# A change to a kernel

A Trainium2 kernel in Tile. Each change is traced through the code before it is run; then its result is given, and at the end why.

## The inputs

From the reference program:

~~~python
D_MODEL = 1024
BATCH = 1
SEQ = 2048
DEPTH = 1
DEC_BATCH = 8
DEC_SEQ = 4
PAST_LEN = 8192
PAGE_SIZE = 128
ATTN_WIDTH = D_MODEL // 2
SSM_WIDTH = D_MODEL - ATTN_WIDTH
HEAD_DIM = 64
N_HEADS = ATTN_WIDTH // HEAD_DIM
N_KV_HEADS = 2
GQA_GROUP = N_HEADS // N_KV_HEADS
KV_WIDTH = N_KV_HEADS * HEAD_DIM
WINDOW = 128
BLOCK = WINDOW
GROUP_CH = 16
N_GROUPS = SSM_WIDTH // GROUP_CH
STATE = 64
IN_WIDTH = ATTN_WIDTH + 2 * KV_WIDTH + SSM_WIDTH
D_FF = 2688
CONV_W = 3
EPS = 1e-5
DT_MIN = 1e-3
DT_MAX = 1e-1
MASK_VALUE = -1e30
kernel_name = "hymba_swa_s5_convffn_step"
_first_inputs = setup_inputs
_narrow_inputs = setup_inputs
~~~

The reference program's inputs, by name, type and shape:

~~~text
x_prompt: float32 [1, 2048, 1024]
x_sample: float32 [8, 4, 1024]
cache_k_win: float32 [1, 8, 128, 2, 64]
cache_v_win: float32 [1, 8, 128, 2, 64]
state_ssm_re: float32 [1, 8, 32, 64]
state_ssm_im: float32 [1, 8, 32, 64]
state_conv: float32 [1, 8, 2, 5376]
norm_mix: float32 [1, 1024]
w_in: float32 [1, 1024, 1280]
sinks: float32 [1, 8]
lam_re: float32 [1, 32, 64]
lam_im: float32 [1, 32, 64]
log_step: float32 [1, 32]
b_re: float32 [1, 32, 64, 16]
b_im: float32 [1, 32, 64, 16]
c_re: float32 [1, 32, 16, 64]
c_im: float32 [1, 32, 16, 64]
d_skip: float32 [1, 512]
w_glu: float32 [1, 512, 512]
b_glu: float32 [1, 512]
g_attn: float32 [1, 512]
g_ssm: float32 [1, 512]
w_out: float32 [1, 1024, 1024]
norm_ffn: float32 [1, 1024]
w_up: float32 [1, 1024, 5376]
conv_w: float32 [1, 3, 5376]
conv_b: float32 [1, 5376]
w_down: float32 [1, 2688, 1024]
norm_final: float32 [1024]
~~~

## The kernel

This version passes the check below. Parts that the changes do not touch are left out, as marked.

~~~python
import math
from contextlib import ExitStack
import numpy as np
import concourse.bass as bass
import concourse.tile as tile
from concourse import mybir
F32 = mybir.dt.float32
F32R = mybir.dt.float32r
BF16 = mybir.dt.bfloat16
AF = mybir.ActivationFunctionType
ALU = mybir.AluOpType
AX = mybir.AxisListType
PSUM = bass.MemoryType.PSUM
DRAM = bass.MemoryType.DRAM
P = 128
D = 1024
SEQ = 2048
DB = 8
DS = 4
NSMP = DB * DS
TOK = SEQ + NSMP
KD = D // P
DFF = 2688
NF = DFF // P
NG = 32
NPAIR = NG // 2
NC = SEQ // 8
CU = NC + 2 * DB
# ... lines 29 to 31 left out
KS = NC + NSMP
MAGIC = 1.5 * 2.0**23
TILES = [(0, 288)] + [(288 + 256 * i, 256) for i in range(7)]
TILESF = [(0, 316, NSMP)] + [(348 + 346 * i, 346, 0) for i in range(4)] + [(1732, 348, 0)]
FGROUPS = [(0, 1), (2, 3), (4, 5)]
NM = 352
# ... lines 38 to 45 stand in the diff
    hi = math.ldexp(round(m * 2**bits) / 2**bits, e)
    return hi, value - hi
class Ctx:
    pass
def split(nc, hi, lo, src, hi_eng, lo_eng):
    if hi_eng is nc.scalar:
        nc.scalar.copy(hi, src)
    else:
        hi_eng.tensor_copy(hi, src)
    lo_eng.tensor_tensor(lo, src, hi.bitcast(F32), ALU.subtract)
def mm3(nc, ps, w, x, first, last):
    nc.tensor.matmul(ps, w[0], x[0], start=first, stop=False)
    nc.tensor.matmul(ps, w[0], x[1], start=False, stop=False)
    nc.tensor.matmul(ps, w[1], x[0], start=False, stop=last)
def rstd(c, pool, ps_pool, pstag, ss, n, ones, nm):
    nc = c.nc
    ps = ps_pool.tile([P, 512], F32, tag=pstag, name=f"st_{nm}")
    nc.tensor.matmul(ps[:, :n], ones, ss, start=True, stop=True)
    ln = pool.tile([P, n], F32, tag="ln", name=f"ln_{nm}")
    nc.scalar.activation(ln, ps[:, :n], AF.Ln, bias=c.eps)
    r0 = pool.tile([P, n], F32, tag="r0", name=f"r0_{nm}")
    nc.scalar.activation(r0, ln, AF.Exp, scale=-0.5)
    t = pool.tile([P, n], F32, tag="rt", name=f"t_{nm}")
    nc.vector.scalar_tensor_tensor(t, ps[:, :n], EPS, r0, ALU.add, ALU.mult)
    nc.vector.scalar_tensor_tensor(t, t, -0.5, r0, ALU.mult, ALU.mult)
    r = pool.tile([P, n], F32, tag="rs", name=f"rs_{nm}", bufs=2)
    nc.vector.scalar_tensor_tensor(r, t, 1.5, r0, ALU.add, ALU.mult)
    return r
def sumsq(c, pool, xs, n, nm, eng=None):
    nc = c.nc
    ss = pool.tile([P, n], F32, tag="ss", name=f"ss_{nm}", bufs=2)
    nc.scalar.activation(ss, xs[0], AF.Square)
    for k, x in enumerate(xs[1:]):
        sq = pool.tile([P, n], F32, tag="sq", name=f"sq_{nm}_{k}", bufs=3)
        nc.scalar.activation(sq, x, AF.Square)
        (eng or nc.vector).tensor_tensor(ss, ss, sq, ALU.add)
    return ss
def load_split_w(c, pool, raw_pool, src, nk, cols, nm, lo_eng=None, hi_eng=None):
    nc = c.nc
    v = src.rearrange("(k p) n -> p k n", p=P)
    out = {}
    for m in cols:
        hi = pool.tile([P, nk, P], F32R, tag=f"{nm}h{m}", name=f"{nm}h{m}")
        lo = pool.tile([P, nk, P], F32R, tag=f"{nm}l{m}", name=f"{nm}l{m}")
        raw = raw_pool.tile([P, nk, P], F32, tag="wraw", name=f"{nm}raw{m}")
        nc.sync.dma_start(raw, v[:, :, m * P : m * P + P])
        split(nc, hi, lo, raw, hi_eng or nc.scalar, lo_eng or nc.gpsimd)
        out[m] = (hi, lo)
    return out
def fexp(c, pool, x, n, nm):
# ... lines 96 to 107 left out
    for i in range(6, 0, -1):
        v.scalar_tensor_tensor(q, q, 1.0 / math.factorial(i), f, ALU.add, ALU.mult)
    out = pool.tile([P, n], F32, tag=f"fe_o{nm}", name=f"o_{nm}")
# ... lines 111 to 117 stand in the diff
    t4 = pool.tile([P] + shape, F32, tag="cm4", name=f"c4_{nm}")
    v.tensor_tensor(t1, ar, br, ALU.mult)
    v.tensor_tensor(t2, ai, bi, ALU.mult)
    v.tensor_tensor(t3, ar, bi, ALU.mult)
    v.tensor_tensor(t4, ai, br, ALU.mult)
# ... lines 123 to 129 stand in the diff
    v.tensor_tensor(t2, i, i, ALU.mult)
    v.tensor_tensor(t1, t1, t2, ALU.add)
    v.tensor_scalar(t1, t1, -0.5, 1.5, ALU.mult, ALU.add)
    v.tensor_tensor(r, r, t1, ALU.mult)
    v.tensor_tensor(i, i, t1, ALU.mult)
def phase_powers(c, pool, tr, ti, wr, wi, nm):
# ... lines 136 to 140 left out
    for lo, n in ((1, 1), (2, 2), (4, 4), (8, 7)):
        b = (P, NPAIR, n)
        cmul(c, pool, tr[:, :, lo + 1 : lo + 1 + n] if lo > 1 else tr[:, :, 2:3],
             ti[:, :, lo + 1 : lo + 1 + n] if lo > 1 else ti[:, :, 2:3],
             tr[:, :, 1 : 1 + n], ti[:, :, 1 : 1 + n],
             tr[:, :, lo : lo + 1].broadcast_to(b), ti[:, :, lo : lo + 1].broadcast_to(b),
             [NPAIR, n], f"{nm}{lo}")
    renorm(c, pool, tr, ti, [NPAIR, 16], nm)
def sincos(c, pool, th, n):
# ... lines 150 to 154 left out
    c1, rest = _split_const(math.pi / 2, 10)
# ... lines 156 to 185 left out
def s5_params(c, keep, pool):
# ... lines 187 to 190 left out
    lre, lim, lst = prm[:, 0, :], prm[:, 1, :], prm[:, 2, :]
# ... lines 192 to 217 left out
    nr, t1, t2, den, fr, fi = f
    v.tensor_scalar(nr, pr[:, g, 1], -1.0, None, ALU.add)
    ni = pi[:, g, 1]
    v.tensor_tensor(t1, lre[:, g], lre[:, g], ALU.mult)
    v.tensor_tensor(t2, lim[:, g], lim[:, g], ALU.mult)
    v.tensor_tensor(den, t1, t2, ALU.add)
    v.reciprocal(den, den)
    v.tensor_tensor(t1, nr, lre[:, g], ALU.mult)
    v.tensor_tensor(t2, ni, lim[:, g], ALU.mult)
    v.tensor_tensor(fr, t1, t2, ALU.add)
    v.tensor_tensor(fr, fr, den, ALU.mult)
    v.tensor_tensor(t1, ni, lre[:, g], ALU.mult)
    v.tensor_tensor(t2, nr, lim[:, g], ALU.mult)
    v.tensor_tensor(fi, t1, t2, ALU.subtract)
    v.tensor_tensor(fi, fi, den, ALU.mult)
    nsfr = pool.tile([P, NG], F32, tag="nsfr", name="nsfr")
    nsfi = pool.tile([P, NG], F32, tag="nsfi", name="nsfi")
    v.tensor_scalar(nsfr, fr, c.sgn, -1.0, ALU.mult, ALU.mult)
    v.tensor_scalar(nsfi, fi, c.sgn, -1.0, ALU.mult, ALU.mult)
    b1, b2 = (pool.tile([P, NG, 16], F32, tag=f"b{i}", name=f"b{i}") for i in range(2))
# ... lines 238 to 254 stand in the diff
    nc.sync.dma_start(c.dsk, a["dskip"])
    q = slice(NG, N)
    r8 = keep.tile([P, NPAIR], F32, tag="r8", name="r8")
# ... lines 258 to 261 left out
    def squared(wr, wi, nm):
        orr = pool.tile([P, NPAIR], F32, tag=f"w{nm}r", name=f"w{nm}r")
        oi = pool.tile([P, NPAIR], F32, tag=f"w{nm}i", name=f"w{nm}i")
        cmul(c, pool, orr, oi, wr, wi, wr, wi, [NPAIR], f"w{nm}")
        renorm(c, pool, orr, oi, [NPAIR], f"w{nm}")
# ... lines 267 to 270 left out
    c.fine = [keep.tile([P, NPAIR, 16], F32, tag=f"fine{i}", name=f"fine{i}") for i in range(2)]
    c.coarse = [keep.tile([P, NPAIR, 16], F32, tag=f"coarse{i}", name=f"coarse{i}") for i in range(2)]
    phase_powers(c, pool, *c.fine, *w, "fi")
    w = squared(c.fine[0][:, :, 8], c.fine[1][:, :, 8], "s16")
    phase_powers(c, pool, *c.coarse, *w, "co")
    h0 = pool.tile([P, 2, NPAIR, DB], F32, tag="h0p", name="h0p")
    nc.sync.dma_start(h0, a["h0pair"])
    c.h4 = [keep.tile([P, NPAIR, DB], F32, tag=f"h4{i}", name=f"h4{i}") for i in range(2)]
    sh = (P, NPAIR, DB)
    cmul(c, pool, c.h4[0], c.h4[1], h0[:, 0], h0[:, 1],
         pr[:, q, 4:5].broadcast_to(sh), pi[:, q, 4:5].broadcast_to(sh), [NPAIR, DB], "h4")
    c.h0s = keep.tile([P, NG, DB], F32, tag="h0s", name="h0s")
    nc.sync.dma_start(c.h0s, a["h0st"])
    c.fin = [keep.tile([P, NPAIR, 1 + DB], F32, tag=f"fin{i}", name=f"fin{i}") for i in range(2)]
def s5_pair(c, pool, ps, gp, uscr, yscr):
    nc, v, gq = c.nc, c.nc.vector, c.nc.gpsimd
    gs = slice(2 * gp, 2 * gp + 2)
    nm = f"s{gp}"
    u = pool.tile([P, 2, CU], F32, tag="u", name=f"u_{nm}", bufs=2)
    nc.sync.dma_start(u, uscr[gs].rearrange("g p c -> p g c"))
    cl = pool.tile([P, 2, 9, 16], F32, tag="cl", name=f"cl_{nm}", bufs=2)
    ct = pool.tile([P, 2, 9, 16], F32, tag="a3", name=f"ct_{nm}")
    vv = pool.tile([P, 2, 8, 16], F32, tag="vv", name=f"vv_{nm}")
    for g in range(2):
        G = 2 * gp + g
        pw = lambda x, n: x[:, G, 0:n].unsqueeze(2).broadcast_to((P, n, 16))
        hb = lambda x, n: x[:, G, :].unsqueeze(1).broadcast_to((P, n, 16))
        v.tensor_tensor(vv[:, g], pw(c.prv[0], 8), hb(c.bb1, 8), ALU.mult)
        v.tensor_tensor(ct[:, g, 0:8], pw(c.prv[1], 8), hb(c.bb2, 8), ALU.mult)
    v.tensor_tensor(vv, vv, ct[:, :, 0:8], ALU.add)
    for g in range(2):
        G = 2 * gp + g
        pw = lambda x, n: x[:, G, 0:n].unsqueeze(2).broadcast_to((P, n, 16))
        hb = lambda x, n: x[:, G, :].unsqueeze(1).broadcast_to((P, n, 16))
        v.tensor_tensor(cl[:, g], pw(c.pr, 9), hb(c.sc1, 9), ALU.mult)
        v.tensor_tensor(ct[:, g], pw(c.pi, 9), hb(c.c2, 9), ALU.mult)
# ... lines 307 to 327 stand in the diff
        nc.tensor.transpose(pk[:, g * P : g * P + P], vv[:, g].rearrange("p s h -> p (s h)"), c.ident)
    for g in range(2):
        nc.tensor.matmul(pk[:, 256 + g * P : 256 + g * P + P], brep[:, g].rearrange("p s h -> p (s h)"),
# ... lines 331 to 333 left out
    for g in range(2):
        v.scalar_tensor_tensor(wk[:, 2 + g, 0:16], c.dmask, c.dsk[:, 2 * gp + g : 2 * gp + g + 1],
                               pk[:, 256 + g * P : 256 + g * P + 16], ALU.mult, ALU.add)
    tp = pool.tile([P, 2, P], F32, tag="tp", name=f"tp_{nm}", bufs=2)
    gq.memset(tp, 0.0)
    for s in range(8):
# ... lines 340 to 345 stand in the diff
        for g in range(2):
            nc.tensor.matmul(pt[64 * g : 64 * g + 64, 0:CU], wk[:, g, 64 * i : 64 * i + 64], u[:, g, :],
                             start=True, stop=True)
    a1 = pool.tile([P, NC], F32, tag="a1", name=f"a1_{nm}")
    a2 = pool.tile([P, NC], F32, tag="a2", name=f"a2_{nm}")
    a3 = pool.tile([P, 288], F32, tag="a3", name=f"a3_{nm}")[:, 0:NC]
    a4 = pool.tile([P, NC], F32, tag="a4", name=f"a4_{nm}")
    v.tensor_tensor(a1, pre[:, 0:NC], erf, ALU.mult)
    v.tensor_tensor(a2, pim[:, 0:NC], eif, ALU.mult)
    v.tensor_tensor(a3, pim[:, 0:NC], erf, ALU.mult)
    v.tensor_tensor(a4, pre[:, 0:NC], eif, ALU.mult)
    gq.tensor_tensor(a1, a1, a2, ALU.add)
    gq.tensor_tensor(a3, a3, a4, ALU.subtract)
    for i, pt in enumerate((pre, pim)):
        v.tensor_tensor(c.fin[i][:, gp, 1 : 1 + DB], c.h4[i][:, gp, :], pt[:, CY:CU], ALU.add)
    zr = pool.tile([P, NC], F32, tag="zr", name=f"zr_{nm}")
    zi = pool.tile([P, NC], F32, tag="zi", name=f"zi_{nm}")
    rb = c.r8[:, gp : gp + 1].broadcast_to((P, NC))
    v.tensor_tensor_scan(zr, rb, a1, 0.0, ALU.mult, ALU.add)
    v.tensor_tensor_scan(zi, rb, a3, 0.0, ALU.mult, ALU.add)
    v.tensor_tensor(a1, zr, erf, ALU.mult)
    v.tensor_tensor(a2, zi, eif, ALU.mult)
    v.tensor_tensor(a3, zr, eif, ALU.mult)
    v.tensor_tensor(a4, zi, erf, ALU.mult)
# ... lines 370 to 383 left out
        py = ps.tile([P, 512], F32, tag="w", name=f"py_{nm}_{g}")
# ... lines 385 to 404 left out
def attention_block(c, pool, ps, b, qhl, kpad, vprev, vcur, ascr):
    nc, v = c.nc, c.nc.vector
    kb = qb = (b % 2) * P
    ss, pts = [], {}
    for kv in range(2):
        nm = f"b{b}_{kv}"
# ... lines 411 to 414 left out
        for hh in range(2):
            pt = ps.tile([P, 512], F32, tag="sc", name=f"sc_{nm}_{hh}")
# ... lines 417 to 421 left out
            for h2 in range(2):
                j = 2 * hh + h2
                lo = P if b == 0 else 0
                v.tensor_tensor_reduce(s[:, j, lo:256], pt[:, 256 * h2 + lo : 256 * h2 + 256],
                                       c.bias[:, 4 * kv + j, lo:256], 1.0, c.sink[:, 4 * kv + j : 4 * kv + j + 1],
                                       ALU.add, ALU.max, m[:, j : j + 1])
        softmax(c, pool, s, m, 4, c.sink[:, 4 * kv : 4 * kv + 4], nm)
        ss.append(s)
        yield 1.4
    for kv in range(2):
        nm = f"b{b}_{kv}"
        for ch in range(2):
            tp = ps.tile([P, 512], F32, tag="w", name=f"tp_{nm}_{ch}")
            for j in range(4):
                nc.tensor.transpose(tp[:, P * j : P * j + P], ss[kv][:, j, P * ch : P * ch + P], c.ident)
            pT = pool.tile([P, 512], F32, tag="pT", name=f"pT_{nm}_{ch}", bufs=4)
            if ch == 0:
                nc.scalar.copy(pT, tp)
            else:
                v.tensor_copy(pT, tp)
            pts[kv, ch] = pT
        yield 0.9
    o_ps = ps.tile([P, 512], F32, tag="w", name=f"o_{b}")
    for ch, vt in ((0, vprev), (1, vcur)):
        for kv in range(2):
            nc.tensor.matmul(o_ps[64 * kv : 64 * kv + 64, :], vt[:, 64 * kv : 64 * kv + 64], pts[kv, ch],
                             start=(ch == 0), stop=(ch == 1))
    o = pool.tile([P, 4, P], F32, tag="o", name=f"osb_{b}", bufs=1)
# ... lines 450 to 456 stand in the diff
    v.tensor_copy(kc[:, :, 256:KS], kf.unsqueeze(1).broadcast_to((P, 4, NSMP)))
    vc = pool.tile([P, DB, P], F32, tag="vc", name="vc")
    nc.sync.dma_start(vc, a["cache_v"])
    bias = pool.tile([P, 2, KS], F32, tag="sbias", name="sbias")
# ... lines 461 to 466 stand in the diff
    v.tensor_copy(vn, vtp[0:NSMP, 0:P])
    s = pool.tile([P, 2, KS], F32, tag="ssc", name="ssc")
    m = pool.tile([P, 2], F32, tag="sm", name="sm")
    for kv in range(2):
        pt = ps.tile([P, 512], F32, tag="sc", name=f"ssc_{kv}")
        r = slice(64 * kv, 64 * kv + 64)
        for pr in range(4):
            nc.tensor.matmul(pt[32 * pr : 32 * pr + 32, 0:KS], qs[r, pr].rearrange("p j t -> p (j t)"), kc[r, pr, :],
                             start=True, stop=True, tile_position=(64 * kv, 32 * pr))
        v.tensor_tensor_reduce(s[:, kv, :], pt[:, 0:KS], bias[:, kv, :], 1.0, sink[:, kv : kv + 1],
                               ALU.add, ALU.max, m[:, kv : kv + 1])
    softmax(c, pool, s, m, 2, sink, "smp")
    yield 2.2
    pts = []
    for kv in range(2):
        tp = ps.tile([P, 512], F32, tag="w", name=f"tps_{kv}")
        for ch in range(2):
            nc.tensor.transpose(tp[:, P * ch : P * ch + P], s[:, kv, P * ch : P * ch + P], c.ident)
        nc.tensor.transpose(tp[0:NSMP, 256:384], s[:, kv, 256:KS], c.ident)
        pT = pool.tile([P, 2, P], F32, tag=f"spT{kv}", name=f"spT_{kv}")
        v.tensor_copy(pT, tp[:, 0:256].rearrange("p (c q) -> p c q", c=2))
        pN = pool.tile([NSMP, P], F32, tag=f"spN{kv}", name=f"spN_{kv}")
        v.tensor_copy(pN, tp[0:NSMP, 256:384])
        pts.append((pT, pN))
    yield 0.8
    o_ps = ps.tile([P, 512], F32, tag="w", name="o_s")
    for kv in range(2):
# ... lines 494 to 496 left out
        for pr in range(4):
            for b2 in range(2):
                nc.tensor.matmul(o_ps[r, 32 * pr : 32 * pr + 32], vc[:, 2 * pr + b2, r], pT[:, b2, 32 * pr : 32 * pr + 32],
                                 start=False, stop=(pr == 3 and b2 == 1))
    o = pool.tile([P, 4, 4, 8], F32, tag="so", name="so")
    nc.scalar.copy(o.rearrange("p j r t -> p r j t"), o_ps[:, 0:P].rearrange("p (r j t) -> p r j t", r=4, j=4))
    nc.sync.dma_start(ascr[:, 0:4, 0:NSMP], o.rearrange("p j r t -> p j (r t)"))
    yield 4.0
def scaled_split(c, pool, xtiles, g, n, nm, bufs):
    nc = c.nc
    out = []
    for k in range(len(xtiles)):
        x = xtiles[k]
        hi = pool.tile([P, n], F32R, tag="hhi", name=f"hh_{nm}_{k}", bufs=bufs)
        lo = pool.tile([P, n], F32R, tag="hlo", name=f"hl_{nm}_{k}", bufs=bufs)
        nc.scalar.activation(hi, x, AF.Copy, scale=g[:, k : k + 1])
        nc.vector.scalar_tensor_tensor(lo, x, g[:, k : k + 1], hi.bitcast(F32), ALU.mult, ALU.subtract)
        out.append((hi, lo))
    return out
def body(tc, a):
    nc = tc.nc
    c = Ctx()
    c.nc, c.tc, c.a = nc, tc, a
# ... lines 520 to 527 stand in the diff
    with ExitStack() as top:
        top.enter_context(tc.manual_schedule(engines={mybir.EngineType.PE}))
        dram = top.enter_context(tc.tile_pool(name="scr", bufs=1, space=DRAM))
        uscr = dram.tile([NG, P, CU], F32, tag="uscr", name="uscr")
        yscr = dram.tile([NG, P, CY], F32, tag="yscr", name="yscr")
        mscr = dram.tile([P, KD, TOK], F32, tag="mscr", name="mscr")
        x2scr = dram.tile([P, KD, TOK], F32, tag="x2scr", name="x2scr")
        h2scr = dram.tile([P, KD, TOK], F32, tag="h2scr", name="h2scr")
        rscr = dram.tile([1, TOK], F32, tag="rscr", name="rscr")
        cst = top.enter_context(tc.tile_pool(name="cst", bufs=1, side="left"))
        vec = cst.tile([P, 3 * KD + 12], F32, tag="vec", name="vec")
        nc.sync.dma_start(vec, a["vec"])
        g_mix, g_ffn, g_fin = vec[:, 0:8], vec[:, 8:16], vec[:, 16:24]
        g_attn, g_ssm, b_glu = vec[:, 24:28], vec[:, 28:32], vec[:, 32:36]
        g_mrg = vec[:, 24:32]
        ones = {}
        for dim in (1024, 512):
            ones[dim] = cst.tile([P, P], F32, tag=f"ones{dim}", name=f"ones{dim}")
            nc.vector.memset(ones[dim], 1.0 / dim)
        c.eps = cst.tile([P, 1], F32, tag="eps", name="eps")
        nc.vector.memset(c.eps, EPS)
        nc.scalar.preload_act_table_set("natural_log_exp_and_others")
        xTv = a["xT"].rearrange("(k p) t -> p k t", p=P)
# ... lines 551 to 556 stand in the diff
        pst, pst_close = psum("p1st", 2)
        def load_x(t0, n, nm):
            xs = []
            for k in range(0, KD, 2):
                x = xh.tile([P, 2, n], F32, tag="x", name=f"x{nm}_{k}", bufs=4)
# ... lines 562 to 574 stand in the diff
        c.ident = cst.tile([P, P], F32, tag="ident", name="ident")
        nc.sync.dma_start(c.ident, a["ident"])
        c.sgn = cst.tile([P, 1], F32, tag="sgn", name="sgn")
# ... lines 578 to 580 left out
        for m in range(4):
            nc.gpsimd.memset(uperm[m][:, 4:8, NC:CY], 0.0)
            nc.gpsimd.memset(uperm[m][:, 0:4, CY:CU], 0.0)
        for it, (t0, n) in enumerate(TILES):
            hl, ss = nxt
            if it + 1 < len(TILES):
                nxt = prep1(it + 1)
            pts = []
            for m in range(4):
                pt = ps.tile([P, 512], F32, tag="pj", name=f"u_{it}_{m}")
                for k in range(KD):
                    mm3(nc, pt[:, :n], [w[:, k, :] for w in wu[m]], hl[k], k == 0, k == KD - 1)
                pts.append(pt)
                if m == 1:
                    r = rstd(c, p1, pst, "st", ss, n, ones[1024], f"p1_{it}")
                    nc.sync.dma_start(rscr[:, t0 : t0 + n], r[0:1, :])
            ns = NSMP if it == 0 else 0
            c0 = (t0 + ns - NSMP) // 8
            for m, pt in enumerate(pts):
                nc.vector.tensor_tensor(uperm[m][:, :, c0 : c0 + 32].rearrange("p s c -> p c s"),
                                        pt[:, ns:n].rearrange("p (c s) -> p c s", s=8),
                                        r[:, ns:n].rearrange("p (c s) -> p c s", s=8), ALU.mult)
                if ns:
                    for dst in (uperm[m][:, 0:4, NC:CY], uperm[m][:, 4:8, CY:CU]):
                        nc.vector.tensor_tensor(dst.rearrange("p t b -> p b t"),
                                                pt[:, 0:ns].rearrange("p (b t) -> p b t", t=4),
                                                r[:, 0:ns].rearrange("p (b t) -> p b t", t=4), ALU.mult)
            if it == 4:
                wq.update(load_split_w(c, wqp, raw, a["w_qkv"], KD, (4, 5, 0), "wq"))
            if it == S5AT:
                tmp, tmp_close = pool("s5tmp", "left")
                s5_params(c, keep, tmp)
                tmp_close()
        def prep2(it):
            t0, n = TILES[it]
            xs = load_x(t0, n, f"2_{it}")
            r = xh.tile([P, n], F32, tag="r", name=f"r2_{it}", bufs=2)
            nc.sync.dma_start(r, rscr[:, t0 : t0 + n].broadcast_to((P, n)))
            return scaled_split(c, xh, xs, g_mix, n, f"p2_{it}", 16), r
        nxt = prep2(0)
        for m in range(4):
            for g in range(8):
                nc.sync.dma_start(uscr[8 * m + g].rearrange("(s h) c -> h s c", h=16), uperm[m][16 * g : 16 * g + 16])
        pst_close()
# ... lines 625 to 630 stand in the diff
        wqb, wqb_close = pool("wqb", "left")
        psj, psj_close = psum("p2ps", 2)
        psa, psa_close = psum("p2pa", 2)
        psw, psw_close = psum("p2pw", 4)
        class PS:
            @staticmethod
            def tile(shape, dt, tag, name):
                return (psa if tag == "sc" else psw).tile(shape, dt, tag=tag, name=name)
        class Raw:
            @staticmethod
            def tile(shape, dt, tag, name):
                return att.tile(shape, dt, tag="s", name=name, bufs=3)
        wq.update(load_split_w(c, wqb, Raw, a["w_qkv"], KD, (1, 2, 3), "wq"))
        c.bias = kvp.tile([P, 8, 256], BF16, tag="bias", name="bias")
        for i in range(2):
            bias = Raw.tile([P, 4, 256], F32, "s", f"braw{i}")
            nc.sync.dma_start(bias, a["bias"][:, 4 * i : 4 * i + 4])
            nc.vector.tensor_copy(c.bias[:, 4 * i : 4 * i + 4], bias)
        c.sink = kvp.tile([P, 8], F32, tag="sink", name="sink")
        nc.sync.dma_start(c.sink, a["sink"])
# ... lines 651 to 663 left out
        st = Ctx()
        st.vprev = vzero
        st.nxt = nxt
        def qkv_tile(it):
            t0, n = TILES[it]
            ns = n - 256
            hl, r = st.nxt
# ... lines 671 to 673 left out
            if ns:
                st.qs = kvp.tile([P, 4, 4, 8], F32, tag="qs", name="qs")
                st.ks = kvp.tile([P, NSMP], F32, tag="ks", name="ks")
                st.vs = kvp.tile([P, NSMP], F32, tag="vs", name="vs")
# ... lines 678 to 680 left out
            def transpose_v(f):
                for b in range(2):
                    tp = PS.tile([P, 512], F32, tag="w", name=f"vt_{it}_{b}")
# ... lines 684 to 687 left out
            vf = None
            for m in (5, 4, 0, 1, 2, 3):
                pt = psj.tile([P, 512], F32, tag="pj", name=f"qkv_{it}_{m}")
# ... lines 691 to 711 left out
                if m == 4:
                    for kv in range(2):
                        rr = slice(64 * kv, 64 * kv + 64)
                        split(nc, kp[0][rr, kv, P:384], kp[1][rr, kv, P:384], f[rr, :], nc.scalar, nc.vector)
# ... lines 716 to 718 left out
                else:
                    vf = f
                yield 2.65
        def attention_tile(it, out):
            qhl, kp, vts = out
            gens = []
            for b in range(2):
                gens.append(attention_block(c, att, PS, 2 * it + b, qhl, kp, st.vprev, vts[b], mscr))
                st.vprev = vts[b]
            return gens
        now = 0.0
        nq = len(TILES)
        cur = qkv_tile(0)
        qi = 0
        s5_next, s5_live, s5_last = 0, [], S5START
        at_live, at_wait = [], []
        fill, fill_at = None, 0.0
        def tail_of_p2():
            xh_close()
# ... lines 738 to 747 stand in the diff
            gel = []
            for m in range(4):
                y = st.glraw.tile([P, 8, CY], F32, tag="y", name=f"y_{m}", bufs=2)
                for g in range(8):
                    nc.sync.dma_start(y[16 * g : 16 * g + 16], yscr[8 * m + g].rearrange("(t h) c -> h t c", h=16))
                gt = gl.tile([P, TOK], F32, tag=f"gel{m}", name=f"gel{m}")
# ... lines 754 to 757 left out
                gel.append(gt)
            st.glraw_close()
            yield 0.0
            for it, (t0, n) in enumerate(TILES):
                ghl = []
                for m in range(4):
                    h = gl.tile([P, n], F32R, tag="ghi", name=f"ghi_{it}_{m}", bufs=8)
                    l = gl.tile([P, n], F32R, tag="glo", name=f"glo_{it}_{m}", bufs=8)
# ... lines 766 to 775 stand in the diff
                    yield 1.35
# ... lines 777 to 785 stand in the diff
                            d = next(e[0])
                            now += d
                            e[2] += 1
                            e[1] = now + (lat[e[2] - 1] if e[2] <= len(lat) else 0.0)
                            did = True
                        except StopIteration:
                            lst.remove(e)
                            did = True
                        break
                if did:
# ... lines 796 to 806 stand in the diff
                continue
            if qi < nq and not any(e[-1] <= qi - 2 for e in at_live + at_wait):
                try:
                    now += next(cur)
                except StopIteration:
                    for g in attention_tile(qi, st.out):
                        at_wait.append((now + ATW, g, qi))
                    qi += 1
                    if qi < nq:
                        cur = qkv_tile(qi)
                continue
            if qi == nq and s5_next == NPAIR and not s5_live and fill is None:
                fill = tail_of_p2()
                at_live.append([fill, now, 0, -1])
                fill_at = now + 14.0
                glu = glu_tiles()
                next(glu)
                continue
            if fill is not None and now >= fill_at and (at_live or at_wait):
                now += next(glu)
                continue
            if not (at_live or s5_live or at_wait or s5_next < NPAIR):
                break
            now += 0.5
        for i in range(2):
            nc.sync.dma_start(a["o_fin"][i], c.fin[i])
        for nm in ("k", "v"):
            nc.sync.dma_start(a[f"o_c{nm}"], a[f"cache_{nm}n"][:, DS:, :])
# ... lines 835 to 840 stand in the diff
        wop, wo_close = pool("wo", "left")
        raw, raw_close = pool("raw4", "left", 2)
# ... lines 843 to 849 stand in the diff
            for k in range(0, KD, 4):
                t = p3.tile([P, 4, n], F32, tag="mt", name=f"mt_{it}_{k}", bufs=2)
                nc.sync.dma_start(t, mscr[:, k : k + 4, t0 : t0 + n])
                mt += [t[:, i, :] for i in range(4)]
            return mt, [sumsq(c, p3, mt[4 * h : 4 * h + 4], n, f"m{h}_{it}", nc.gpsimd) for h in range(2)]
        def merged_norm(it, mt, ss):
            n = TILES[it][1]
            hl = []
            for half in range(2):
                r = rstd(c, p3, pst, "st", ss[half], n, ones[512], f"m{half}_{it}")
                for k in range(4 * half, 4 * half + 4):
                    f = p3.tile([P, n], F32, tag="mf", name=f"mf_{it}_{k}", bufs=2)
                    nc.vector.scalar_tensor_tensor(f, mt[k], g_mrg[:, k : k + 1], r, ALU.mult, ALU.mult)
                    h = p3.tile([P, n], F32R, tag="mhi", name=f"mh_{it}_{k}", bufs=16)
                    l = p3.tile([P, n], F32R, tag="mlo", name=f"ml_{it}_{k}", bufs=16)
# ... lines 865 to 874 stand in the diff
            def ffn_norm(it, xs, ss):
                t0, n = TILES[it]
                r = rstd(c, p3, pst, "st", ss, n, ones[1024], f"f_{it}")
                for k in range(KD):
                    h = p3b.tile([P, n], F32, tag="h2", name=f"h2_{it}_{k}", bufs=3)
                    nc.vector.scalar_tensor_tensor(h, xs[k], g_ffn[:, k : k + 1], r, ALU.mult, ALU.mult)
                    nc.sync.dma_start(h2scr[:, k, t0 : t0 + n], h)
            old = None
            for it, (t0, n) in enumerate(TILES):
                hl = nxt
                xs = []
                for m in range(KD):
                    xm = p3b.tile([P, n], F32, tag="xm", name=f"xm_{it}_{m}", bufs=13)
                    nc.sync.dma_start(xm, xTv[:, m, t0 : t0 + n])
                    pt = ps.tile([P, 512], F32, tag="mm", name=f"wo_{it}_{m}")
                    for k in range(KD):
                        mm3(nc, pt[:, :n], [w[:, k, :] for w in wo[m]], hl[k], k == 0, k == KD - 1)
                    nc.vector.tensor_tensor(xm, xm, pt[:, :n], ALU.add)
                    nc.sync.dma_start(x2scr[:, m, t0 : t0 + n], xm)
                    xs.append(xm)
                    if it + 1 < len(TILES):
                        if m == 0:
                            sums = merged_sums(it + 1)
                        if m == 3:
                            nxt = merged_norm(it + 1, *sums)
                    if m == 2 and old is not None:
                        ffn_norm(*old)
                old = (it, xs, sumsq(c, p3b, xs, n, f"f_{it}", nc.vector))
            ffn_norm(*old)
        ps_close()
        pst_close()
        psj_close()
        wp, wp_close = pool("fw", "right", 2)
        ha, ha_close = pool("fha", "right")
        psu, psu_close = psum("fpu", 4)
        psd, psd_close = psum("fpd", 3)
        pst, pst_close = psum("fst", 1)
        h2 = {}
        def load_h2(ti, hp):
            t0, npr, ns = TILESF[ti]
            hh = hp.tile([P, KD, NM], F32R, tag="h2h", name=f"h2h_{ti}")
            hl = hp.tile([P, KD, NM], F32R, tag="h2l", name=f"h2l_{ti}")
            if ns:
                nc.vector.memset(hh.bitcast(F32)[:, :, ns : ns + 2], 0.0)
                nc.vector.memset(hl.bitcast(F32)[:, :, ns : ns + 2], 0.0)
                pieces = [(0, 0, ns), (ns + 2, ns, npr)]
            else:
                pieces = [(0, t0 - 2, npr + 2)]
            for k in range(0, KD, 2):
# ... lines 924 to 930 stand in the diff
            for half in range(2):
                wr = wp.tile([P, KD, P], F32, tag="wur", name=f"wur_{gi}_{j}_{half}")
                nc.sync.dma_start(wr, a["w_up"][j, half])
                h = wp.tile([P, KD, P], F32R, tag="wuh", name=f"wuh_{gi}_{j}_{half}", bufs=3)
                l = wp.tile([P, KD, P], F32R, tag="wul", name=f"wul_{gi}_{j}_{half}", bufs=3)
                split(nc, h, l, wr, nc.scalar, nc.gpsimd)
                ws.append((h, l))
# ... lines 938 to 943 left out
        hb, hb_close = pool("fhb", "left")
        load_h2(1, hb)
        tp, tp_close = pool("ft", "left", 2)
        cw = tp.tile([P, 2 * NF, 4], F32, tag="cw", name="cw", bufs=1)
        nc.sync.dma_start(cw, a["convwb"])
        prev = tp.tile([P, 2 * NF, DB, 2], F32, tag="prev", name="prev", bufs=1)
        nc.sync.dma_start(prev, a["cprev"])
        tails = tp.tile([P, 2 * NF, NSMP], F32, tag="tails", name="tails", bufs=1)
        tailp = tp.tile([P, 2 * NF, 2], F32, tag="tailp", name="tailp", bufs=1)
        accs, acts = {}, {}
        def load_acc(ti):
            t0, npr, ns = TILESF[ti]
# ... lines 956 to 958 left out
        def up(ti, j, ws):
            t0, npr, ns = TILESF[ti]
            n = npr + ns
            hh, hl = h2[ti]
            cvs = []
            for half in range(2):
                e = half * NF + j
                pt = psu.tile([P, 512], F32, tag="up", name=f"up_{ti}_{j}_{half}")
# ... lines 967 to 977 left out
                if ns:
                    nc.scalar.copy(tails[:, e, :], pt[:, 0:ns])
                    nc.scalar.activation(cc[:, 0:ns], pt[:, 0:ns], AF.Identity, bias=w[3], scale=w[2])
                    cs = cc[:, 0:ns].rearrange("p (b t) -> p b t", t=DS)
                    us = pt[:, 0:ns].rearrange("p (b t) -> p b t", t=DS)
# ... lines 983 to 989 left out
                cvs.append(cc)
# ... lines 991 to 993 left out
            ah = tp.tile([P, NM], F32R, tag="ah", name=f"ah_{ti}_{j}", bufs=2 * QF + 1)
            al = tp.tile([P, NM], F32R, tag="al", name=f"al_{ti}_{j}", bufs=2 * QF + 1)
            split(nc, ah[:, :n], al[:, :n], ca[:, :n], nc.scalar, nc.gpsimd)
            acts[ti, j] = (ah, al)
        def down(grp, wds):
            for ti in grp:
                n = sum(TILESF[ti][1:])
                x = accs[ti]
                for m in range(KD):
                    pt = psd.tile([P, 512], F32, tag="dn", name=f"dn_{ti}_{max(wds)}_{m}")
                    for i, j in enumerate(wds):
# ... lines 1005 to 1020 stand in the diff
                load_acc(ti)
            wds = {}
            for j in range(NF):
                ws = ws0 if (gi, j) == (0, 0) else load_wup(gi, j)
                wr = tp.tile([P, D], F32, tag="wdr", name=f"wdr_{gi}_{j}")
                nc.sync.dma_start(wr, a["w_down"][j * P : j * P + P, :])
                wdh = tp.tile([P, D], F32R, tag="wdh", name=f"wdh_{gi}_{j}", bufs=QF + 1)
                wdl = tp.tile([P, D], F32R, tag="wdl", name=f"wdl_{gi}_{j}", bufs=QF + 1)
                split(nc, wdh, wdl, wr, nc.scalar, nc.gpsimd)
                wds[j] = (wdh, wdl)
                for i, ti in enumerate(grp):
                    up(ti, j, ws)
                    if j == NF - 1 and gi + 1 < len(FGROUPS):
# ... lines 1034 to 1046 stand in the diff
        hb_close()
        ha_close()
        wp_close()
        pst_close()
        psd_close()
        psu_close()
def constants():
    f = np.float32
    slopes = np.exp2(-8.0 * np.arange(1, 9) / 8).astype(f)
    qi = np.arange(P)[:, None]
    ki = np.arange(256)[None, :]
    dist = qi + P - ki
    ok = (dist >= 0) & (dist < P)
    bias = np.empty((P, 8, 256), f)
    for h in range(8):
        bias[:, h, :] = np.where(ok, -slopes[h] * dist.astype(f), f(MASK))
    bs = np.full((P, 2, KS), MASK, f)
    for row in range(P):
        pr, j, b2, t = row // 32, (row // 8) % 4, (row // 4) % 2, row % 4
        for kv in range(2):
            sl = slopes[4 * kv + j]
            for w in range(P):
                if w > t:
                    bs[row, kv, P * b2 + w] = -sl * f(t + P - w)
            for t2 in range(t + 1):
# ... lines 1072 to 1075 left out
def layout(i):
# ... lines 1077 to 1111 left out
    f["sink"] = np.tile(sk[None, :], (P, 1))
# ... lines 1113 to 1118 left out
def results(r):
# ... lines 1120 to 1129 left out
    st = [fin[i].transpose(2, 1, 0).reshape(1 + DB, NG, 64) for i in range(2)]
# ... lines 1131 to 1148 left out
~~~

## The check

Each version is built for the chip and then run in the instruction-level simulator with its race detector on. The run must end, and the outputs must be finite and agree with the reference within bounds. A version can fail by a data race, a semaphore race, a deadlock, NaN or inf, wrong values, a read of memory that it has not written, or a refusal by the build. The simulator fills memory that was never written with NaN and refuses most reads of bytes that still belong to an earlier tile. Tile gives a tile its slot at its first write; tiles of one tag take their slots in the order in which the code first writes them, while other ready work may be reordered; a deadlock over slots is found when the kernel is built. The race detector takes semaphore waits and drains, with what follows from them, as order. Queue order serves between TensorE's matmuls and transposes, except in the row-tile case below; on another engine it does not order a compute instruction's write after an earlier compute instruction's read, whatever the distance. It also counts as data races, when nothing orders them, two engines on one PSUM bank and 32-partition quadrant, reads included; two matmuls from different row tiles of one tiling mode into one bank and quadrant; and two Pool instructions in which different Q7 cores both read or both write the same 16 partitions, the cores being counted from each operand's start partition. A wait on an engine's compute instruction covers its earlier compute instructions. Most reads of SBUF or PSUM bytes last written under another tensor's name are refused, padding included.

## Change 1, to the kernel above

~~~diff
--- before.py
+++ after.py
@@ -38,8 +38,8 @@
 QF = 2
 YB = 1
 S5AT, S5START, S5GAP = 6, 6.0, 11.0
-LAT_S5 = (6.0, 4.0, 14.0)
-LAT_AT = (0.0, 7.0, 5.0, 3.0, 0.0)
+LAT_S5 = (12.0, 4.0, 18.0)
+LAT_AT = (4.0, 7.0, 5.0, 3.0, 0.0)
 ATW = 5.0
 def _split_const(value, bits):
     m, e = math.frexp(value)
@@ -111,7 +111,7 @@
     v.scalar_tensor_tensor(out, q, 1.0, p2, ALU.add, ALU.mult)
     return out
 def cmul(c, pool, dr, di, ar, ai, br, bi, shape, nm, eng=None):
-    v = eng or c.nc.vector
+    v = eng or c.nc.gpsimd
     t1 = pool.tile([P] + shape, F32, tag="cm1", name=f"c1_{nm}")
     t2 = pool.tile([P] + shape, F32, tag="cm2", name=f"c2_{nm}")
     t3 = pool.tile([P] + shape, F32, tag="cm3", name=f"c3_{nm}")
@@ -123,7 +123,7 @@
     v.tensor_tensor(dr, t1, t2, ALU.subtract)
     v.tensor_tensor(di, t3, t4, ALU.add)
 def renorm(c, pool, r, i, shape, nm):
-    v = c.nc.vector
+    v = c.nc.gpsimd
     t1 = pool.tile([P] + shape, F32, tag="cm1", name=f"n1_{nm}")
     t2 = pool.tile([P] + shape, F32, tag="cm2", name=f"n2_{nm}")
     v.tensor_tensor(t1, r, r, ALU.mult)
@@ -238,17 +238,18 @@
     sc1, kc2 = (keep.tile([P, NG, 16], F32, tag=f"sc{i}", name=f"sc{i}") for i in range(2))
     for i, t in enumerate((b1, b2, sc1, kc2)):
         nc.sync.dma_start(t, a["s5bc"][:, i])
+    gq = nc.gpsimd
     sh = (P, NG, 16)
     bb1 = keep.tile([P, NG, 16], F32, tag="bb1", name="bb1")
     bb2 = keep.tile([P, NG, 16], F32, tag="bb2", name="bb2")
     t = pool.tile([P, NG, 16], F32, tag="bbt", name="bbt")
     ub = lambda x: x.unsqueeze(2).broadcast_to(sh)
-    v.tensor_tensor(bb1, b1, ub(fr), ALU.mult)
-    v.tensor_tensor(t, b2, ub(nsfi), ALU.mult)
-    v.tensor_tensor(bb1, bb1, t, ALU.add)
-    v.tensor_tensor(bb2, b2, ub(nsfr), ALU.mult)
-    v.tensor_tensor(t, b1, ub(fi), ALU.mult)
-    v.tensor_tensor(bb2, bb2, t, ALU.subtract)
+    gq.tensor_tensor(bb1, b1, ub(fr), ALU.mult)
+    gq.tensor_tensor(t, b2, ub(nsfi), ALU.mult)
+    gq.tensor_tensor(bb1, bb1, t, ALU.add)
+    gq.tensor_tensor(bb2, b2, ub(nsfr), ALU.mult)
+    gq.tensor_tensor(t, b1, ub(fi), ALU.mult)
+    gq.tensor_tensor(bb2, bb2, t, ALU.subtract)
     v.tensor_scalar(sc1, sc1, c.sgn, None, ALU.mult)
     c.bb1, c.bb2, c.sc1, c.c2 = bb1, bb2, sc1, kc2
     c.dsk = keep.tile([P, NG], F32, tag="dsk", name="dsk")
@@ -307,21 +308,6 @@
     v.tensor_tensor(cl, cl, ct, ALU.subtract)
     brep = pool.tile([P, 2, 8, 16], F32, tag="brep", name=f"brep_{nm}")
     nc.scalar.copy(brep, c.bb1[:, gs, :].unsqueeze(2).broadcast_to((P, 2, 8, 16)))
-    er = pool.tile([P, 16, 16], F32, tag="er", name=f"er_{nm}")
-    ei = pool.tile([P, 16, 16], F32, tag="ei", name=f"ei_{nm}")
-    sh = (P, 16, 16)
-    fb = lambda x: x[:, gp, :].unsqueeze(1).broadcast_to(sh)
-    cb = lambda x: x[:, gp, :].unsqueeze(2).broadcast_to(sh)
-    t1 = pool.tile([P, 16, 16], F32, tag="a1", name=f"et1_{nm}")
-    t2 = pool.tile([P, 16, 16], F32, tag="a2", name=f"et2_{nm}")
-    gq.tensor_tensor(t1, cb(c.coarse[0]), fb(c.fine[0]), ALU.mult)
-    gq.tensor_tensor(t2, cb(c.coarse[1]), fb(c.fine[1]), ALU.mult)
-    gq.tensor_tensor(er, t1, t2, ALU.subtract)
-    gq.tensor_tensor(t1, cb(c.coarse[0]), fb(c.fine[1]), ALU.mult)
-    gq.tensor_tensor(t2, cb(c.coarse[1]), fb(c.fine[0]), ALU.mult)
-    gq.tensor_tensor(ei, t1, t2, ALU.add)
-    erf = er.rearrange("p k j -> p (k j)")
-    eif = ei.rearrange("p k j -> p (k j)")
     yield 0.0
     pk = ps.tile([P, 512], F32, tag="w", name=f"pk_{nm}")
     for g in range(2):
@@ -340,6 +326,21 @@
         w = 16 * (8 - s)
         nc.sync.dma_start(tp[16 * s : 16 * s + 16, :, P - w : P], wk[16 * s : 16 * s + 16, 2:4, 0:w])
     yield 0.8
+    er = pool.tile([P, 16, 16], F32, tag="er", name=f"er_{nm}")
+    ei = pool.tile([P, 16, 16], F32, tag="ei", name=f"ei_{nm}")
+    sh = (P, 16, 16)
+    fb = lambda x: x[:, gp, :].unsqueeze(1).broadcast_to(sh)
+    cb = lambda x: x[:, gp, :].unsqueeze(2).broadcast_to(sh)
+    t1 = pool.tile([P, 16, 16], F32, tag="a1", name=f"et1_{nm}")
+    t2 = pool.tile([P, 16, 16], F32, tag="a2", name=f"et2_{nm}")
+    gq.tensor_tensor(t1, cb(c.coarse[0]), fb(c.fine[0]), ALU.mult)
+    gq.tensor_tensor(t2, cb(c.coarse[1]), fb(c.fine[1]), ALU.mult)
+    gq.tensor_tensor(er, t1, t2, ALU.subtract)
+    gq.tensor_tensor(t1, cb(c.coarse[0]), fb(c.fine[1]), ALU.mult)
+    gq.tensor_tensor(t2, cb(c.coarse[1]), fb(c.fine[0]), ALU.mult)
+    gq.tensor_tensor(ei, t1, t2, ALU.add)
+    erf = er.rearrange("p k j -> p (k j)")
+    eif = ei.rearrange("p k j -> p (k j)")
     pre = ps.tile([P, 512], F32, tag="w", name=f"pre_{nm}")
     pim = ps.tile([P, 512], F32, tag="w", name=f"pim_{nm}")
     for i, pt in enumerate((pre, pim)):
@@ -450,7 +451,7 @@
     nc.scalar.copy(o, o_ps.rearrange("p (j q) -> p j q", j=4))
     nc.sync.dma_start(ascr[:, 0:4, NSMP + b * P : NSMP + b * P + P], o)
     yield 1.9
-def sample_attention(c, pool, ps, qs, kf, vf, ascr):
+def sample_loads(c, pool, kf):
     nc, v, a = c.nc, c.nc.vector, c.a
     kc = pool.tile([P, 4, KS], F32, tag="kc", name="kc")
     nc.sync.dma_start(kc[:, :, 0:256], a["kcache"])
@@ -461,6 +462,10 @@
     nc.sync.dma_start(bias, a["bias_s"])
     sink = pool.tile([P, 2], F32, tag="ssink", name="ssink")
     nc.sync.dma_start(sink, a["sink_s"])
+    return kc, vc, bias, sink
+def sample_attention(c, pool, ps, qs, vf, loads, ascr):
+    nc, v = c.nc, c.nc.vector
+    kc, vc, bias, sink = loads
     vtp = ps.tile([P, 512], F32, tag="w", name="vtp_s")
     nc.tensor.transpose(vtp[0:NSMP, 0:P], vf, c.ident)
     vn = pool.tile([NSMP, P], F32, tag="vn", name="vn")
@@ -520,8 +525,8 @@
     def pool(name, side, bufs=1):
         p = tc.tile_pool(name=name, bufs=bufs, side=side, reuse_waits="tile")
         return p.__enter__(), lambda: p.__exit__(None, None, None)
-    def psum(name, bufs):
-        p = tc.tile_pool(name=name, bufs=bufs, space=PSUM)
+    def psum(name, bufs, side="left"):
+        p = tc.tile_pool(name=name, bufs=bufs, space=PSUM, side=side)
         return p.__enter__(), lambda: p.__exit__(None, None, None)
     def after_preload():
         return tc.issue_after(tc.keep_in_program_order(nc.scalar.preload_act_table_set("natural_log_exp_and_others")).ins)
@@ -551,6 +556,8 @@
         wqp, wq_close = pool("wq", "right")
         xh, xh_close = pool("xh", "right")
         keep, keep_close = pool("keep", "left")
+        p1w, p1w_close = pool("p1w", "left")
+        p1u, p1u_close = pool("p1u", "left")
         p1, p1_close = pool("p1", "left")
         raw, raw_close = pool("raw1", "left", 2)
         ps, ps_close = psum("p1ps", 6)
@@ -562,13 +569,15 @@
                 nc.sync.dma_start(x, xTv[:, k : k + 2, t0 : t0 + n])
                 xs += [x[:, 0, :], x[:, 1, :]]
             return xs
-        uperm = [p1.tile([P, 8, CU], F32, tag=f"up{m}", name=f"up{m}") for m in range(4)]
+        uperm = [p1u.tile([P, 8, CU], F32, tag=f"up{m}", name=f"up{m}") for m in range(4)]
         wu, wq = {}, {}
         def prep1(it):
             t0, n = TILES[it]
+            if it == 0:
+                wu.update(load_split_w(c, p1w, raw, a["w_u"], KD, range(1), "wu", nc.vector))
             xs = load_x(t0, n, f"1_{it}")
             if it == 0:
-                wu.update(load_split_w(c, p1, raw, a["w_u"], KD, range(4), "wu", nc.gpsimd))
+                wu.update(load_split_w(c, p1w, raw, a["w_u"], KD, range(1, 4), "wu", nc.gpsimd))
             hl = scaled_split(c, xh, xs, g_mix, n, f"p1_{it}", 16)
             return hl, sumsq(c, p1, xs, n, f"p1_{it}", nc.gpsimd)
         nxt = prep1(0)
@@ -625,6 +634,8 @@
         ps_close()
         raw_close()
         p1_close()
+        p1u_close()
+        p1w_close()
         kvp, kvp_close = pool("kv", "left")
         att, att_close = pool("att", "left", 2)
         s5p, s5_close = pool("s5", "left")
@@ -738,10 +749,12 @@
             wq_close()
             wqb_close()
             s5_close()
+            st.glups = psj
             smp, st.smp_close = pool("smp", "left")
+            loads = sample_loads(c, smp, st.ks)
             st.gl, st.gl_close = pool("glu", "right")
             st.glraw, st.glraw_close = pool("raw3", "right", 2)
-            return sample_attention(c, smp, PS, st.qs, st.ks, st.vs, mscr)
+            return sample_attention(c, smp, PS, st.qs, st.vs, loads, mscr)
         def glu_tiles():
             gl = st.gl
             w = load_split_w(c, gl, st.glraw, a["w_glu"], 4, range(4), "wg", nc.vector)
@@ -766,10 +779,10 @@
                     split(nc, h, l, gel[m][:, t0 : t0 + n], nc.scalar, nc.gpsimd)
                     ghl.append((h, l))
                 for m in range(4):
-                    pt = psj.tile([P, 512], F32, tag="pj", name=f"glu_{it}_{m}")
+                    pt = st.glups.tile([P, 512], F32, tag="pj", name=f"glu_{it}_{m}")
                     for k in range(4):
                         mm3(nc, pt[:, :n], [x[:, k, :] for x in w[m]], ghl[k], k == 0, k == 3)
-                    sg = gl.tile([P, n], F32, tag="sg", name=f"sg_{it}_{m}", bufs=2)
+                    sg = gl.tile([P, n], F32, tag="sg", name=f"sg_{it}_{m}", bufs=3)
                     nc.scalar.activation(sg, pt[:, :n], AF.Sigmoid, bias=b_glu[:, m : m + 1])
                     nc.vector.tensor_tensor(sg, sg, gel[m][:, t0 : t0 + n], ALU.mult)
                     nc.sync.dma_start(mscr[:, 4 + m, t0 : t0 + n], sg)
@@ -777,9 +790,13 @@
         while True:
             did = False
             for lst, lat in ((at_live, LAT_AT), (s5_live, LAT_S5)):
+                if lst is at_live and qi == nq - 1 and not any(e[3] <= nq - 3 for e in at_live + [[0, 0, 0, w[2]] for w in at_wait]):
+                    continue
                 for e in list(lst):
                     first = lst[0]
                     if lst is at_live and e is not first and e[3] >= 0 and first[3] >= 0 and first[2] < e[2] + 3:
+                        continue
+                    if lst is s5_live and e is not first and first[2] < 3:
                         continue
                     if e[1] <= now:
                         try:
@@ -796,11 +813,11 @@
                     break
             if did:
                 continue
-            if at_wait and sum(e[3] >= 0 for e in at_live) < 2 and at_wait[0][0] <= now:
+            if at_wait and not (qi == nq - 1 and at_wait[0][2] == nq - 2) and sum(e[3] >= 0 for e in at_live) < 2 and at_wait[0][0] <= now:
                 _, g, ti = at_wait.pop(0)
                 at_live.append([g, now, 0, ti])
                 continue
-            if s5_next < NPAIR and all(e[2] >= 3 for e in s5_live) and now >= s5_last:
+            if s5_next < NPAIR and all(e[2] >= 2 for e in s5_live) and now >= s5_last:
                 s5_live.append([s5_pair(c, s5p, PS, s5_next, uscr, yscr), now, 0])
                 s5_next += 1
                 s5_last = now + S5GAP
@@ -835,6 +852,8 @@
         st.smp_close()
         psw_close()
         psa_close()
+        psg, psg_close = psum("p2pg", 4)
+        st.glups = psg
         att_close()
         kvp_close()
         keep_close()
@@ -843,7 +862,7 @@
         wo = load_split_w(c, wop, raw, a["w_out"], KD, range(KD), "wo", nc.vector, nc.vector)
         raw_close()
         p3, p3_close = pool("p3", "left")
-        pst, pst_close = psum("p3st", 2)
+        pst, pst_close = psum("p3st", 2, "right")
         def merged_sums(it):
             t0, n = TILES[it]
             mt = []
@@ -865,10 +884,15 @@
                     split(nc, h, l, f, nc.scalar, nc.gpsimd)
                     hl.append((h, l))
             return hl
+        sums = merged_sums(0)
+        rest = 0
         for _ in glu:
-            pass
+            rest += 1
+        print("GLU REST", rest)
         with after_preload():
-            nxt = merged_norm(0, *merged_sums(0))
+            nxt = merged_norm(0, *sums)
+        psg_close()
+        with after_preload():
             st.gl_close()
             p3b, p3b_close = pool("p3b", "left")
             ps, ps_close = psum("p3ps", 4)
@@ -924,7 +948,7 @@
                 st = ha.tile([P, 2, NM], F32, tag="h2s", name=f"h2s_{ti}_{k}", bufs=2)
                 for o, s, w in pieces:
                     nc.sync.dma_start(st[:, :, o : o + w], h2scr[:, k : k + 2, s : s + w])
-                    split(nc, hh[:, k : k + 2, o : o + w], hl[:, k : k + 2, o : o + w], st[:, :, o : o + w], nc.scalar, nc.vector)
+                    split(nc, hh[:, k : k + 2, o : o + w], hl[:, k : k + 2, o : o + w], st[:, :, o : o + w], nc.scalar, (nc.vector, nc.gpsimd)[k % 4 // 2])
             h2[ti] = (hh, hl)
         def load_wup(gi, j):
             ws = []
@@ -1005,16 +1029,22 @@
                         mm3(nc, pt[:, :n], [w[:, m * P : m * P + P] for w in wds[j]],
                             [t[:, :n] for t in acts[ti, j]], i == 0, i == len(wds) - 1)
                     nc.vector.tensor_tensor(x[:, m, :n], x[:, m, :n], pt[:, :n], ALU.add)
-        def final(grp):
-            for ti in grp:
-                t0, npr, ns = TILESF[ti]
-                n = npr + ns
-                xs = [accs[ti][:, k, :n] for k in range(KD)]
-                ss = sumsq(c, tp, xs, n, f"fo_{ti}", nc.vector)
-                r = rstd(c, tp, pst, "st", ss, n, ones[1024], f"fo_{ti}")
-                for k in range(KD):
-                    nc.vector.scalar_tensor_tensor(xs[k], xs[k], g_fin[:, k : k + 1], r, ALU.mult, ALU.mult)
-                    nc.sync.dma_start(a["o_y"][k * P : k * P + P, t0 : t0 + n], xs[k])
+        def final_sums(ti):
+            return sumsq(c, tp, [accs[ti][:, k, : sum(TILESF[ti][1:])] for k in range(KD)], sum(TILESF[ti][1:]), f"fo_{ti}", nc.vector)
+        def final(ti, ss):
+            t0, npr, ns = TILESF[ti]
+            n = npr + ns
+            r = rstd(c, tp, pst, "st", ss, n, ones[1024], f"fo_{ti}")
+            for k in range(KD):
+                x = accs[ti][:, k, :n]
+                nc.vector.scalar_tensor_tensor(x, x, g_fin[:, k : k + 1], r, ALU.mult, ALU.mult)
+                nc.sync.dma_start(a["o_y"][k * P : k * P + P, t0 : t0 + n], x)
+        def last_down(grp, wds):
+            down(grp[:1], wds)
+            s0 = final_sums(grp[0])
+            down(grp[1:], wds)
+            s1 = final_sums(grp[1])
+            todo.append(lambda: (final(grp[0], s0), final(grp[1], s1)))
         todo = []
         for gi, grp in enumerate(FGROUPS):
             for ti in grp:
@@ -1034,13 +1064,11 @@
                         load_h2(FGROUPS[gi + 1][i], (ha, hb)[i])
                     if todo:
                         todo.pop(0)()
-                if (j + 1) % QF == 0 or j == NF - 1:
-                    todo.append(lambda g=grp, w=wds: down(g, w))
-                    if j == NF - 1:
-                        todo.append(lambda g=grp: final(g))
+                if j % QF == 0:
+                    todo.append(lambda g=grp, w=wds, f=(last_down if j == NF - 1 else down): f(g, w))
                     wds = {}
-        for f in todo:
-            f()
+        while todo:
+            todo.pop(0)()
         nc.sync.dma_start(a["o_tail"][:, :, 0:2], tailp)
         nc.sync.dma_start(a["o_tail"][:, :, 2:], tails)
         tp_close()
~~~

### Trace

**Step 1. The hunks in order.**
- LAT_S5 and LAT_AT grow: trace-time pacing only.
- `cmul`, `renorm` and the six `bb1`/`bb2` operations move from `nc.vector` to `nc.gpsimd`.
- In `s5_pair`, the `er`/`ei` block (tags er, ei, a1, a2) moves past `yield 0.8`.
- `sample_loads` is cut out of `sample_attention` and called in `tail_of_p2`.
- `psum` gains `side`.
- Pools p1w and p1u are split from p1, and `w_u` is loaded as range(1), then range(1, 4).
- GLU takes PSUM from `st.glups`: psj, later psg (4 banks). Tag sg goes to 3 buffers.
- The scheduler gains gates on tile nq-2 and on S5.
- p3st goes right, `merged_sums(0)` moves before the GLU remainder, and `print` is added.
- `load_h2` alternates its low-half engine.
- `down`/`final` are regrouped with `last_down`.

**Step 2. Gpsimd arithmetic.** Is each operand legal? Tiles such as `pool.tile([P] + shape, F32, tag="cm1"...)` and `bb1` are SBUF, fp32 and start at partition 0; no printed one is PSUM, which the Trainium skill's GPSIMD page forbids to that engine. That page also warns that consecutive Pool instructions do not fence Q7 cores against each other. Here every printed operand spans 128 partitions from 0, so core k reads and writes only its own sixteen. The operands `fr`, `nsfi`, `nsfr` and `fi` come from the vector engine through tracked tiles, and Tile places those waits. `renorm`'s `tensor_scalar` takes two immediates.

**Step 3. Moved `er`/`ei`.** Is any name used before its definition? Between the old and new places are `pk`, `brep`, `wk`, `tp`; none uses `erf`, `eif`, `fb` or `cb`. `gq` is bound at the top. Tag a1 holds `et1`, then `a1_`; `er` and `ei` have consumed `et1` before `v.tensor_tensor(a1, pre[:, 0:NC], erf, ...)` first writes the next tile. Tag a2 is alike. Across pairs, `first[2] < 3` keeps a second pair from its first step until the first has made three, the old start condition. The earlier append at `e[2] >= 2` writes no tile, because a generator does nothing until its first `next`. Lines 370 to 404 are left out.

**Step 4. Scheduler gates: can the Python loop stall?** nq = 8. At qi = 7, attention is skipped only when no tile of index 5 or less remains in `at_live` or `at_wait`. The QKV branch requires exactly that, `not any(e[-1] <= qi - 2 ...)`, so it runs and qi becomes 8, which lifts both gates. If a tile up to 5 remains, the gate is open, and `at_wait` is withheld only when its head is tile 6. Progress exists in each state. Tile 7's QKV before tile 6's attention keeps tiles 6 and 7 live together, which the old rule already permitted. The V buffer count is in omitted lines.

**Step 5. pT slots.** Bufs is 4. The second block reaches its transposes at e[2] = 2, needing first[2] >= 5, after the first block's `o_ps` matmuls. No crossed wait is seen.

**Step 6. Sample loads.** `kf` is `st.ks`, written by QKV tile 0. `kc`, `vc`, `bias`, `sink` are written in `sample_loads` and returned in the order in which they are unpacked. `smp` opens after `s5_close()`.

**Step 7. P1 pools.** The left stack above cst is keep, p1w, p1u, p1, raw; closing runs raw, p1, p1u, p1w. `wu` gets key 0, then 1 to 3, before the first matmul. Two `wraw` buffers rotate with no held reader.

**Step 8. PSUM banks.** During P2: 2 + 2 + 4 = 8. After psw and psa close: psj 2 + psg 4 + p3st 2 = 8. After `psg_close()`, p3ps 4 gives 8 again. On the left, psg sits above psj and closes first; then `ps_close`, `pst_close`, `psj_close`. FFN has 4 + 3 + 1 = 8. Each GLU `pt` lives within one step between yields, so the switch of `st.glups` splits no tile.

**Step 9. Early `merged_sums(0)`.** It loads `mscr[:, k : k + 4, 0:288]` for k = 0 and 4. Rows 4 to 7 are written only by GLU: `nc.sync.dma_start(mscr[:, 4 + m, t0 : t0 + n], sg)`. Have all four m of tile 0 been issued when the loop breaks? The yield of 1.35 stands inside the m loop, and the first `next(glu)` stops at `yield 0.0`, so four more are needed.

Let F be the moment `fill` starts; `fill_at` is F+14. With only the sample generator live: its first step goes to F+2.2 and then waits 4.0; at about F+6.2 it adds 0.8 and waits 7.0. At about F+14 its third step adds 4.0, giving F+18, with the next turn at F+23. Now `now >= fill_at` and `at_live` is non-empty: GLU runs at 18, 19.35, 20.7 and 22.05, ending at 23.4. That is four steps, m = 0 to 3. If half-unit rounding delays the third step, a GLU step comes before it, and the 5.0 wait still fits four.

With attention still live, its steps may take part of that window, but a surviving block brings its own waits of 7, 5 and 3 for GLU to fill. An unlucky ending, a block's last 1.9 step inside the window, could leave three. Is that ending likely? S5 must be wholly done before F. Each pair needs 12 + 4 + 0.8 and its third step before the next begins, so sixteen pairs take about 300 or more, and then the last finishes. Attention is probably drained or has long waits left. The margin is thin because step costs in omitted lines enter, but the printed minimum gives exactly enough. Attention rows 0 to 3 of tile 0 are written by then, the sample columns by the sample generator's third step.

**Step 10. After it.** GLU's remaining writes go to tiles 1 to 7; Tile orders `merged_sums(1)` after them. `mt` has two buffers and tile 0 uses two, read by `merged_norm(0, *sums)` before tile 1's loads. The added sg buffer is 288*4 = 1152 bytes per partition; the space total cannot be formed.

**Step 11. load_h2.** `k % 4 // 2` gives 0, 1, 0, 1. Gpsimd reads the SBUF stage and `hh.bitcast(F32)`, written by the scalar engine, and writes F32R, as `split` does elsewhere. Slices per k are disjoint.

**Step 12. FFN regrouping.** NF = 21, QF = 2. Groups are {0}, {1,2}, ..., {19,20}. At j = 3 the weights 1, 2, 3 fill three slots; acts hold four plus `up(t0,3)`, five of five, then the pop runs `down({1,2})` before `up(t1,3)`. At the group's end, next j = 0: weights 19, 20, 0 and the fifth act, then `last_down` runs. It issues both sums into the two `ss` slots and appends the finals; after the second `up` they are popped, before `{0}` is appended. For the last group, `while todo` also picks up the appended lambda. Each sum follows the last `down` of its tile, and FIFO order keeps earlier downs first.

**Step 13. Weighing.** No fault is certain. The riskiest access is the load of `mscr` rows 4 to 7 by `merged_sums(0)`; it is closed by `now += next(glu)` running at least four times in the sample generator's last 5.0 wait. If that count fell short, a read of unwritten DRAM would come first; next would be slots hidden in omitted lines. The forecast is a pass.

Verdict before the run: it passes the check (chance of passing: 77 in 100).

### Result

The version deadlocked.

~~~text
DeadlockException: Deadlock detected!
Tile r2_4_3760 (needed by I-3761, InstDMACopy from kernel.py::627) is waiting for a slot of tag 'r' of pool 'xh' (bufs=2); all of that tag's slots are held by r2_2_2406, r2_3_3188.
Tile tp_s3_3260 (needed by I-3261, InstMemset from kernel.py::324) is waiting for a slot of tag 'tp' of pool 's5' (bufs=2); all of that tag's slots are held by tp_s1_2845, tp_s2_2997.
Tile hh_p2_4_0_3762 (needed by I-3764, InstActivation from kernel.py::517) is waiting for a slot of tag 'hhi' of pool 'xh' (bufs=16); all of that tag's slots are held by hh_p2_2_0_2408, hh_p2_2_1_2412, hh_p2_2_2_2416, hh_p2_2_3_2420, hh_p2_2_4_2424, hh_p2_2_5_2428, hh_p2_2_6_2432, hh_p2_2_7_2436, hh_p2_3_0_3190, hh_p2_3_1_3194, hh_p2_3_2_3198, hh_p2_3_3_3202, hh_p2_3_4_3206, hh_p2_3_5_3210, hh_p2_3_6_3214, hh_p2_3_7_3218.
Tile cl_s3_3059 (needed by I-3067, InstTensorTensor from kernel.py::306) is waiting for a slot of tag 'cl' of pool 's5' (bufs=2); all of that tag's slots are held by cl_s1_2647, cl_s2_2857.
Tile u_s3_3057 (needed by I-3058, InstDMACopy from kernel.py::291) is waiting for a slot of tag 'u' of pool 's5' (bufs=2); all of that tag's slots are held by u_s1_2645, u_s2_2855.
Tile brep_s4_3393 (needed by I-3394, InstTensorCopy from kernel.py::310) is waiting for a slot of tag 'brep' of pool 's5' (bufs=1); all of that tag's slots are held by brep_s3_3072.
Tile et1_s3_3332 (needed by I-3334, InstTensorTensor from kernel.py::336) is waiting for a slot of tag 'a1' of pool 's5' (bufs=1); all of that tag's slots are held by a1_s2_3090.
Tile et2_s3_3333 (needed by I-3335, InstTensorTensor from kernel.py::337) is waiting for a slot of tag 'a2' of pool 's5' (bufs=1); all of that tag's slots are held by a2_s2_3091.
Tile a3_s2_3092 (needed by I-3096, InstTensorTensor from kernel.py::356) is waiting for a slot of tag 'a3' of pool 's5' (bufs=1); all of that tag's slots are held by ct_s3_3060.
[cut]
~~~

## Trying a fix

The message, cut at its end, has `a3_s2_3092` waiting for the one slot of tag 'a3', held by `ct_s3_3060`; `cl_s3_3059` waits for 'cl', held by `cl_s1_2647` and `cl_s2_2857`. Pair 3's first step was therefore traced before pair 2's third. The start test `e[2] >= 2` appends pair 3 while pair 2 has two steps. The new gate reads only `first`, pair 1, still live with three, and lets pair 3 run. `ct_s3` is released only by the subtract into `cl_s3`, which needs pair 1's `cl`; pair 1's releasing matmuls, in omitted lines, likely sit behind pair 3's matmul into `pk`, which reads `cl_s3`. The repair tried here holds each pair behind all older ones. Mending the gate keeps the early append; `at_live` has only two attention blocks, so its test suffices.

~~~diff
--- before.py
+++ after.py
@@ -797,5 +797,5 @@
                     if lst is at_live and e is not first and e[3] >= 0 and first[3] >= 0 and first[2] < e[2] + 3:
                         continue
-                    if lst is s5_live and e is not first and first[2] < 3:
+                    if lst is s5_live and any(x[2] < 3 for x in lst[: lst.index(e)]):
                         continue
                     if e[1] <= now:
~~~

Pair 3 now starts after pair 2's third step, so `a3_s2` precedes `ct_s3`. If pair 1's third step is at T, pair 3's second is at T+16.8+12 or later, while pair 1's fourth is ready at T+18 plus an omitted yield; older pairs are polled first. No slot or byte is added. The risks are that hidden yield, tile 7's QKV ahead of tile 6's attention, and the GLU tile 0 count behind the early `merged_sums(0)`. Chance of passing: 80 in 100.

The patched version passed the check.

The run confirms that holding each pair behind all older ones removes the deadlock, though nothing was run on a chip. The patch cures the fault and keeps the early append; it gives up only a younger pair's first step ahead of an older pair's third. Pair 1's releasing matmuls lie in left-out lines, so the PE part of the try's chain is a guess. The GLU step count and the other hunks passed together; none was tested alone.

## Why change 1 failed

Tile gives slots in the order of first writes in the code, and here the Python scheduler decides that order. The single-buffer tag 'a3' is written early in a pair's life by `ct` and late by `a3`. A younger pair's `ct` may stand ahead of an older pair's `a3` only if it can be released without waiting on that `a3`. With three pairs live `ct_s3` was not released: the subtract into `cl_s3` waited for a 'cl' slot. Emitting each pair's late write before the next pair's early one is a sufficient order that rules the case out.

The original kernel was protected by `all(e[2] >= 3 for e in s5_live)`, a test over all live pairs rather than over the oldest alone.

On a chip. The build stops while the instructions are being ordered, so no program exists and nothing reaches a chip.

The trace in hindsight. Step 3 went wrong. It said `first[2] < 3` "keeps a second pair from its first step until the first has made three, the old start condition". The old condition was over all live pairs; the new gate reads only `lst[0]`. Two live pairs were assumed and a third was never tried.

Pacing from the printed lines shows it. Let s1 take step two at t and s2 be appended. S1's third step comes at about t+5 and its next not before about t+23. S2 steps first at about t, since `lst[0]` is still s0 with three steps, and second at about t+13, with its third after t+17. At about t+13 the gap of 11.0 is over, so s3 enters and starts.

Step 9's claim that each pair needs its third step before the next begins fails for the same reason. Its risk, rows 4 to 7 of `mscr` read too early, stands on lines that the patched version leaves unchanged, and that version passed the check; the failing build never tested the trace's tight count of four GLU steps.

To carry over. When a start condition over all live generators is loosened and replaced by a gate on the first one, run the scheduler with three live, and look at each tag whose slots are shared by an early and a late step. Where a younger pair's early write can come ahead of an older pair's late one, check that the early tile can be released without anything that waits on the late one.
